# A change to a kernel

A Trainium2 kernel in Tile. Each change is traced through the code before it is run; then its result is given, and at the end why.

## The inputs

From the reference program:

~~~python
D_MODEL = 1024
BATCH = 1
SEQ = 2048
DEPTH = 1
GRID_W = 64
F32 = jnp.float32
EPS = 1e-6
HY_WIDTH = D_MODEL // 4
NA_HEAD_DIM = 64
NA_WIDTH = D_MODEL // 2
NA_HEADS = NA_WIDTH // NA_HEAD_DIM
POOL_WIDTH = D_MODEL // 4
POOL_WINDOWS = (2, 4, 8, 16)
POOL_GROUPS = len(POOL_WINDOWS)
POOL_GROUP_DIM = POOL_WIDTH // POOL_GROUPS
IN_WIDTH = 3 * HY_WIDTH + 3 * NA_WIDTH + POOL_WIDTH
SHORT_CONV = 3
FILTER_EMB = 33
FILTER_BANDS = (FILTER_EMB - 1) // 2
FILTER_HIDDEN = 64
DECAY_FAST = 0.3
DECAY_SLOW = 1.5
DECAY_TARGET = 1e-2
NA_KH_MAX = 8
NA_KW = 16
N_EXPERTS = 16
EC_CAPACITY = 2
EXPERT_FF = 2 * D_MODEL
kernel_name = 'hybrid_hyena_natten_pool_ecmoe_encoder'
_drawn_inputs = setup_inputs
def setup_inputs(seed: int = 0) -> dict:
    key = jax.random.key(seed)
    ks = jax.random.split(key, 24)
    n = lambda k, s, sc: jax.random.normal(k, s, F32) * sc
    gain = lambda k, s: 1.0 + 0.02 * jax.random.normal(k, s, F32)
    L_ = DEPTH
    return {
        'x': jax.random.normal(ks[0], (BATCH, SEQ, D_MODEL), F32),
        'norm1_g': gain(ks[1], (L_, D_MODEL)),
        'w_in': n(ks[2], (L_, D_MODEL, IN_WIDTH), D_MODEL ** -0.5),
        'hy_short_w': n(ks[3], (L_, SHORT_CONV, 3 * HY_WIDTH), SHORT_CONV ** -0.5),
        'hy_short_b': n(ks[4], (L_, 3 * HY_WIDTH), 0.02),
        'hy_f_w1': n(ks[5], (L_, FILTER_EMB, FILTER_HIDDEN), FILTER_EMB ** -0.5),
        'hy_f_b1': n(ks[6], (L_, FILTER_HIDDEN), 0.02),
        'hy_f_w2': n(ks[7], (L_, FILTER_HIDDEN, FILTER_HIDDEN), FILTER_HIDDEN ** -0.5),
        'hy_f_b2': n(ks[8], (L_, FILTER_HIDDEN), 0.02),
        'hy_f_wout': n(ks[9], (L_, FILTER_HIDDEN, 2 * HY_WIDTH), FILTER_HIDDEN ** -0.5),
        'hy_f_freq': gain(ks[10], (L_, FILTER_HIDDEN)),
        'hy_skip': n(ks[11], (L_, HY_WIDTH), 1.0),
        'na_rpb': n(ks[12], (L_, NA_HEADS, 2 * NA_KH_MAX - 1, 2 * NA_KW - 1), 0.02),
        'pool_w': n(ks[13], (L_, POOL_GROUPS, POOL_GROUP_DIM, POOL_GROUP_DIM), POOL_GROUP_DIM ** -0.5),
        'pool_scale': 1.0 + 0.1 * jax.random.normal(ks[14], (L_, POOL_WIDTH), F32),
        'mix_norm_g': gain(ks[15], (L_, D_MODEL)),
        'w_out': n(ks[16], (L_, D_MODEL, D_MODEL), D_MODEL ** -0.5),
        'norm2_g': gain(ks[17], (L_, D_MODEL)),
        'w_router': n(ks[18], (L_, D_MODEL, N_EXPERTS), D_MODEL ** -0.5),
        'w_gate': n(ks[19], (L_, N_EXPERTS, D_MODEL, EXPERT_FF), D_MODEL ** -0.5),
        'w_up': n(ks[20], (L_, N_EXPERTS, D_MODEL, EXPERT_FF), D_MODEL ** -0.5),
        'w_down': n(ks[21], (L_, N_EXPERTS, EXPERT_FF, D_MODEL), EXPERT_FF ** -0.5),
        'final_g': gain(ks[22], (D_MODEL,)),
    }
def setup_inputs(seed=0):
    import zlib
    import numpy as np
    out = dict(_drawn_inputs(seed))
    spreads = {}
    factors = {'hy_short_b': 3.504,
     'hy_f_b1': 3.81,
     'hy_f_b2': 3.735,
     'hy_f_freq': 4.953,
     'na_rpb': 4.748,
     'mix_norm_g': 3.292,
     'norm2_g': 4.972,
     'final_g': 2.827}
    for name, (base, spread) in spreads.items():
        noise = np.random.default_rng([zlib.crc32(name.encode()), seed]).standard_normal(out[name].shape)
        drawn = base * np.exp(spread * noise) if base else spread * noise
        out[name] = __import__('jax').numpy.asarray(drawn.astype(out[name].dtype))
    for name, factor in factors.items():
        out[name] = (out[name] * factor).astype(out[name].dtype)
    return out
~~~

## The kernel

This version passes the check below. Parts that the changes do not touch are left out, as marked.

~~~python
import contextlib
import itertools
import math
import numpy as np
import concourse.bass as bass
import concourse.tile as tile
from concourse import mybir
F = mybir.dt.float32
R = mybir.dt.float32r
BF = mybir.dt.bfloat16
I32 = mybir.dt.int32
U32 = mybir.dt.uint32
AF = mybir.ActivationFunctionType
OP = mybir.AluOpType
AX = mybir.AxisListType
PSUM = bass.MemoryType.PSUM
DRAM = bass.MemoryType.DRAM
L = 2048
D = 1024
EPS = 1e-6
NE = 16
CAP = 256
FF = 2048
BIG = 1.0e30
DIGITS = (4, 4, 4, 3)
MAGIC = 12582912.0
TWO_PI_BELOW = 6.283185
F1, F2, H1, HZ, HY = 0,0,0,0,0
def _parts(m):
    m = np.ascontiguousarray(m).astype(np.float32)
    h = ((m.view(np.uint32) + np.uint32(0x800)) & np.uint32(0xFFFFF000)).view(np.float32)
    return h, m - h
def _consts():
    c = {}
    c["ident"] = np.eye(128, dtype=np.float32)
    n1 = np.arange(128)
    n2 = np.arange(16)
    n = 16 * n1[:, None] + n2[None, :]
    j = np.arange(64)
    fwd = np.zeros((128, 16, 2, 64, 2))
    inv = np.zeros((64, 2, 16, 2, 128))
    for a in range(2):
        k1 = 2 * j + a
        th = 2.0 * np.pi * ((n[:, :, None] * k1[None, None, :]) % 4096) / 4096.0
        fwd[:, :, a, :, 0] = np.cos(th)
        fwd[:, :, a, :, 1] = -np.sin(th)
        tt = np.transpose(th, (2, 1, 0))
        inv[:, 0, :, a, :] = np.cos(tt) * (2.0 / 4096.0)
        inv[:, 1, :, a, :] = -np.sin(tt) * (2.0 / 4096.0)
    alt = 1.0 - 2.0 * (n1 % 2)
    fwd[:, :, 0, 0, 1] = alt[:, None]
    inv[0, 1, :, 0, :] = alt[None, :] * (2.0 / 4096.0)
    c["dft_f"] = np.stack(_parts(fwd.reshape(128, 16, 2, 128)), axis=2)
    c["dft_g"] = np.ascontiguousarray(fwd.reshape(128, 16, 2, 128)).astype(np.float32)
    c["dft_i"] = np.ascontiguousarray(inv.reshape(128, 16, 2, 128)).astype(np.float32)
    k2 = np.arange(16)
    ph = 2.0 * np.pi * ((n2[:, None] * k2[None, :]) % 16) / 16.0
    cs, sn = np.cos(ph), np.sin(ph)
    ph32 = 2.0 * np.pi * ((n2[:, None] * (1 + 2 * k2[None, :])) % 32) / 32.0
    c32, s32 = np.cos(ph32), np.sin(ph32)
    z = np.zeros((4, 2, 16, 2, 4, 16))
    iv = np.zeros((2, 4, 16, 4, 2, 16))
    for s in range(4):
        z[s, 0, :, 0, s, :] = cs
        z[s, 1, :, 0, s, :] = sn
        z[s, 0, :, 1, s, :] = -sn
        z[s, 1, :, 1, s, :] = cs
        iv[0, s, :, s, 0, :] = cs.T
        iv[1, s, :, s, 0, :] = -sn.T
        iv[0, s, :, s, 1, :] = sn.T
        iv[1, s, :, s, 1, :] = cs.T
    z0, iv0 = z.copy(), iv.copy()
    z0[0] = 0.0
# ... lines 74 to 108 left out
    edge = np.zeros((128, 2, 16), f32)
    for g, w in enumerate((2, 4, 8, 16)):
        rows = slice((g % 2) * 64, (g % 2) * 64 + 64)
        wr[rows, g // 2] = 1.0 / w
        for q in range(16):
            tt = q if q < 8 else L - 16 + q
            cnt = min(L, tt + w // 2) - max(0, tt - w // 2)
            edge[rows, g // 2, q] = f32(1.0) / f32(cnt)
    c["pool_e"] = np.concatenate([wr, edge.reshape(128, 32)], axis=1)
    p = np.arange(128)
    c["same_e"] = (p[:, None] % 16 == p[None, :] % 16).astype(f32)
    c["prev_e"] = ((p[:, None] % 16 == p[None, :] % 16) & (p[:, None] // 16 < p[None, :] // 16)).astype(f32)
    jt = np.array([[q * 4.0 ** (n - 1 - k) * 2.0 ** (-9 * ph) for q in range(4)]
                   for ph, n in enumerate(DIGITS) for k in range(n)], f32)
    c["search"] = np.tile(jt.reshape(1, -1), (128, 1))
    c["iota"] = np.tile(np.arange(256, dtype=f32)[None], (128, 1))
# ... lines 125 to 129 left out
def _layouts(a):
    f = np.zeros((128, 451), np.float32)
    f[0:33, 0:64] = a["hy_f_w1"][0]
    for h in range(2):
        r = slice(h * 64, h * 64 + 64)
        f[r, 64 + h * 64:128 + h * 64] = a["hy_f_w2"][0]
        f[r, 192:448] = a["hy_f_wout"][0][:, h * 256:h * 256 + 256]
        for q, n in enumerate(("hy_f_b1", "hy_f_b2", "hy_f_freq")):
            f[r, 448 + q] = a[n][0]
    g = np.zeros((128, 258), np.float32)
# ... lines 140 to 148 left out
    return {"par_f": f, "par_p": g, "par_h": h, "rpb_r": np.ascontiguousarray(rpb).reshape(120, 31)}
def _bc(ap, n, rows=128):
    return bass.AP(tensor=ap.tensor, offset=ap.offset, ap=[[0, rows], [1, n]])
class Trunk:
    def __init__(self, tc, i, o, c):
        self.tc, self.nc, self.i, self.o, self.c = tc, tc.nc, i, o, c
        self.n = 0
    def name(self, s):
        self.n += 1
        return f"{s}_{self.n}"
    def sb(self, pool, shape, tag, dt=F, bufs=None):
        kw = {} if bufs is None else {"bufs": bufs}
        return pool.tile(list(shape), dt, tag=tag, name=self.name(tag), **kw)
    def bank(self, tag, shape=(128, 512)):
        pool, bufs = self.psb[tag]
        return pool.tile(list(shape), F, tag=tag, name=self.name(tag), bufs=bufs)
    def rms(self, pool, ss, n, w):
        a = self.sb(pool, [128, w], f"rms_a{w}", bufs=2)
        self.nc.gpsimd.tensor_scalar(a, ss, 1.0 / n, EPS, op0=OP.mult, op1=OP.add)
        r = self.sb(pool, [128, w], f"rms_r{w}", bufs=2)
        self.nc.gpsimd.tensor_tensor(r, a, self.mhalf[:, 0:w], op=OP.pow)
        self.mark = self.nc.cur_bb.bb.instructions[-1]
        return r
    def split(self, hi, lo, src):
        self.nc.scalar.activation(hi, src, AF.Copy)
        self.nc.vector.tensor_tensor(lo, src, hi.bitcast(F), op=OP.subtract)
    def mm3(self, out, lh, ll, rh, rl, start, stop):
        mm = self.nc.tensor.matmul
        mm(out, lhsT=lh, rhs=rh, start=start, stop=False)
        mm(out, lhsT=lh, rhs=rl, start=False, stop=False)
        mm(out, lhsT=ll, rhs=rh, start=False, stop=stop)
    def prep(self, pool, early, chunk, out):
        nc = self.nc
        x = self.i["x"].rearrange("b s d -> (b s) d")
        th = self.sb(pool, [128, 8, 512], "hT_h", R, bufs=2)
        tl = self.sb(pool, [128, 8, 512], "hT_l", R, bufs=2)
        out[chunk] = th, tl
        for t in range(4):
            xt = self.sb(early, [128, D], "x0", bufs=4)
            nc.sync.dma_start(xt, x[(chunk * 4 + t) * 128:(chunk * 4 + t + 1) * 128])
            if chunk + t == 0:
                nc.sync.dma_start(self.g1, _bc(self.i["norm1_g"], D))
            sq = self.sb(pool, [128, D], "e2", BF, bufs=4)
            ss = self.sb(pool, [128, 1], "ss1", bufs=3)
            nc.scalar.activation(sq, xt, AF.Square, accum_out=ss)
            rs = self.rms(pool, ss, D, 1)
            nc.vector.scalar_tensor_tensor(xt, xt, rs, self.g1, op0=OP.mult, op1=OP.mult)
            for q in range(2):
                pt = self.bank("tp")
                for d in range(4):
                    dd = q * 4 + d
                    nc.tensor.transpose(pt[:, d * 128:(d + 1) * 128], xt[:, dd * 128:(dd + 1) * 128], self.ident)
                pv = pt.rearrange("p (d t) -> p d t", d=4)
                self.split(th[:, q * 4:q * 4 + 4, t * 128:(t + 1) * 128],
                           tl[:, q * 4:q * 4 + 4, t * 128:(t + 1) * 128], pv)
            yield
    def proj(self, pool, early):
        nc, i = self.nc, self.i
        w_in = i["w_in"][0].rearrange("(c p) n -> p c n", p=128)
        self.g1 = self.sb(early, [128, D], "g1", bufs=1)
        ht = {}
        for _ in self.prep(pool, early, 0, ht):
            pass
        groups = ((1, 2), (0, 9), (7, 8), (5, 6), (3, 4))
        for half, group in itertools.product(range(2), groups):
            if 3 in group:
                rows = slice(half * 16, half * 16 + 16)
                for k, (c0, k0, nk) in enumerate(self.CB):
                    nc.gpsimd.dma_start(self.Vc[k][rows], self.Vd.rearrange("(r c) n -> r c n", c=64)[rows, k0:k0 + nk])
            w = {}
            for s in group:
                wh, wl = [], []
                for q in range(2):
                    raw = self.sb(pool, [128, 4, 256], "w1_r", bufs=2)
                    nc.sync.dma_start(raw, w_in[:, q * 4:q * 4 + 4, s * 256:(s + 1) * 256])
                    h = self.sb(pool, [128, 4, 256], "w1_h", R, bufs=4)
                    l = self.sb(pool, [128, 4, 256], "w1_l", R, bufs=4)
                    self.split(h, l, raw)
                    wh += [h[:, d] for d in range(4)]
                    wl += [l[:, d] for d in range(4)]
                w[s] = wh, wl
            for ch in range(2):
                chunk = half * 2 + ch
                ahead = None
                if group == groups[-1] and chunk == 1 or group == groups[0] and ch == 0:
                    ahead = self.prep(pool, early, chunk + 1, ht)
                for s, m in itertools.product(group, range(2)):
                    if ahead:
                        next(ahead)
                    self.slab(pool, s, m, chunk, *w[s], *ht[chunk])
                    yield half, s
    def slab(self, pool, s, m, chunk, wh, wl, hh, hl):
        nc = self.nc
        pt = self.bank("mm")
        if s in (7, 8):
            for t2 in range(2):
                sl = slice((m * 2 + t2) * 128, (m * 2 + t2 + 1) * 128)
                for d in range(8):
                    self.mm3(pt[:, t2 * 256:(t2 + 1) * 256], hh[:, d, sl], hl[:, d, sl],
                             wh[d], wl[d], d == 0, d == 7)
            ev = self.sb(pool, [128, 2, 256], "e2", bufs=4)
            nc.scalar.activation(ev, pt.rearrange("p (a b) -> p a b", a=2), AF.Copy)
            t0 = (chunk * 4 + m * 2) * 128
            dst = self.Vd[t0:t0 + 256, (s - 7) * 256:(s - 6) * 256]
            nc.scalar.dma_start(dst.rearrange("(a p) n -> p a n", p=128), ev)
            return
        for d in range(8):
            self.mm3(pt, wh[d][:, m * 128:(m + 1) * 128], wl[d][:, m * 128:(m + 1) * 128],
                     hh[:, d, :], hl[:, d, :], d == 0, d == 7)
        tok = slice(chunk * 512, chunk * 512 + 512)
        if s in (3, 4):
            qh = self.sb(pool, [128, 4, 8, 16], "e2", R, bufs=4)
            ql = self.sb(pool, [128, 4, 8, 16], "e2", R, bufs=4)
            pv = pt.rearrange("p (r b c) -> p b r c", r=8, b=4)
            nc.scalar.activation(qh[:, 0:2], pv[:, 0:4:3], AF.Copy, scale=-0.125)
            nc.scalar.activation(qh[:, 2:4], pv[:, 1:3], AF.Copy, scale=-0.125)
            for k, b in enumerate(self.QB):
                nc.vector.scalar_tensor_tensor(ql[:, k], pv[:, b], -0.125, qh[:, k].bitcast(F),
                                               op0=OP.mult, op1=OP.subtract)
            r0 = (s - 3) * 256 + m * 128
            for eng, dst, src in ((nc.scalar, self.QHd, qh), (nc.gpsimd, self.QLd, ql)):
                eng.dma_start(dst[r0:r0 + 128, tok].bitcast(F), src.rearrange("p b r c -> p (b r c)").bitcast(F))
        elif s in (5, 6):
            kh = self.sb(pool, [128, 512], "e2", R, bufs=4)
            kl = self.sb(pool, [128, 512], "e2", R, bufs=4)
            self.split(kh, kl, pt)
            r0 = (s - 5) * 256 + m * 128
            nc.scalar.dma_start(self.KHd[r0:r0 + 128, tok].bitcast(F), kh.bitcast(F))
            nc.gpsimd.dma_start(self.KLd[r0:r0 + 128, tok].bitcast(F), kl.bitcast(F))
        else:
            ev = self.sb(pool, [128, 512], "e2", bufs=4)
            nc.scalar.activation(ev, pt, AF.Copy)
            r0 = (s if s < 3 else 3) * 256 + m * 128
            nc.scalar.dma_start(self.Ud[r0:r0 + 128, tok], ev)
    def filt(self, pool):
        nc, i, c = self.nc, self.i, self.c
        sb = lambda shape, tag, dt=F, bufs=1: self.sb(pool, shape, tag, dt, bufs)
        t2 = lambda shape=(128, 512), dt=F: sb(shape, "t2", dt, 8)
        t4 = lambda shape, dt=F: sb(shape, "t4", dt, 5)
        pf = sb([128, 451], "f_par")
        nc.gpsimd.dma_start(pf, c["par_f"])
        if HZ + HY + F2 < 3:
            nc.gpsimd.dma_start(self.d3, c["dft_3"])
        if HZ + HY + F2 > 0:
            nc.gpsimd.dma_start(self.d2.bitcast(F), c["dft_2"])
        w1, w2, wo = pf[0:33, 0:64], pf[:, 64:192], pf[:, 192:448]
# ... lines 295 to 297 left out
        def sine(out, src, b):
            u, k, r = t2(), t2(), t2()
            nc.vector.tensor_scalar(u, src, par[:, b:b + 1], par[:, 3:4], op0=OP.add, op1=OP.mult)
            nc.vector.tensor_scalar(k, u, MAGIC, None, op0=OP.add)
            nc.vector.scalar_tensor_tensor(r, k, MAGIC, u, op0=OP.subtract, op1=OP.subtract, reverse1=True)
            nc.scalar.activation(out, r, AF.Sin, scale=TWO_PI_BELOW)
        hid = sb([128, L], "f_hid")
        for b in range(4):
            fe = t4([33, 2, 512])
            nc.gpsimd.dma_start(fe, c["feat"][:, :, b * 512:(b + 1) * 512])
            p1 = self.bank("fl")
# ... lines 309 to 317 left out
        for q in range(8):
            n0 = 2 * q
            dec = t4([128, 2, 2, 256])
            nc.gpsimd.dma_start(dec, c["decay"][:, n0:n0 + 2])
            if F1:
                fm = sb([128, 2, 2, 2, 128], "f_dft", R, 2)
                nc.gpsimd.dma_start(fm.bitcast(F), c["dft_f"][:, n0:n0 + 2])
# ... lines 325 to 329 left out
                pf = self.bank("fl", (128, 2, 256))
                for e in range(2):
                    nc.tensor.matmul(pf[:, e, :], lhsT=hv[h * 64:h * 64 + 64, n0 + e, :], rhs=wo[h * 64:h * 64 + 64, :],
                                     start=True, stop=True)
                f = t2((128, 2, 256))
                nc.vector.tensor_tensor(f, pf, dec[:, :, h, :], op=OP.mult)
                fb.append(f)
            for a in range(2):
                eo, eh = t2((128, 2, 256), R), t2((128, 2, 256), R) if F1 else None
                nc.gpsimd.tensor_tensor(eo.bitcast(F), fb[0], fb[1], op=OP.subtract if a else OP.add)
                if F1:
                    self.split(eh, eo, eo.bitcast(F))
                pa = self.bank("tp", (128, 2, 256))
                for e in range(2):
                    if F1:
                        self.mm3(pa[:, e, :], fm[:, e, 0, a, :], fm[:, e, 1, a, :], eh[:, e, :], eo[:, e, :], True, True)
                    else:
                        nc.tensor.matmul(pa[:, e, :], lhsT=fm[:, e, a, :], rhs=eo[:, e, :].bitcast(F), start=True, stop=True)
                self.to_groups(t2((128, 2, 256)), self.Fd, a, n0, pa)
            yield
        for g4 in range(8):
            at, ah = t4([128, 4, 256], R), t4([128, 4, 256], R) if F2 else None
            nc.gpsimd.dma_start(at.bitcast(F), self.Fd[g4 * 4:g4 * 4 + 4].rearrange("g p n -> p g n"))
            if F2:
                self.split(ah, at, at.bitcast(F))
            ht = t4([128, 4, 256])
            for g2 in range(2):
                ph = self.bank("fl", (128, 2, 256))
                for e in range(2):
                    k, x = g2 * 2 + e, 0 if g4 + g2 + e else 2
                    if F2:
                        self.mm3(ph[:, e, :], self.d2[:, 0, x], self.d2[:, 1, x], ah[:, k, :], at[:, k, :], True, True)
                    else:
                        nc.tensor.matmul(ph[:, e, :], lhsT=self.d3[:, x], rhs=at[:, k, :].bitcast(F), start=True, stop=True)
                nc.scalar.activation(ht[:, g2 * 2:g2 * 2 + 2, :], ph, AF.Copy)
            nc.scalar.dma_start(self.Hd[g4 * 4:g4 * 4 + 4].rearrange("g p n -> p g n"), ht)
            yield
    def to_groups(self, ev, dst, a, n0, pa):
        self.nc.scalar.activation(ev, pa, AF.Copy)
        v = dst.rearrange("(a g) (r n) c -> a (g r) n c", a=2, n=16)
        self.nc.scalar.dma_start(v[a, :, n0:n0 + 2, :], ev)
    def hyena(self, pool):
        nc, i, c = self.nc, self.i, self.c
        sb = lambda shape, tag, dt=F, bufs=1: self.sb(pool, shape, tag, dt, bufs)
        t2 = lambda dt=F: sb([128, 2, 256], "t2", dt, 8)
        t4 = lambda shape, dt=F: sb(shape, "t4", dt, 5)
        ph = sb([128, 26], "hy_par")
        nc.gpsimd.dma_start(ph, c["par_h"])
        sw = ph[:, 0:18].rearrange("p (t k) -> p t k", k=3)
        sbias, skip = ph[:, 18:24], ph[:, 24:26]
        N = 1024
        def conv(t, y, part):
            u = t4([128, N + 2])
            a = part * N
            lo, hi = max(a - 1, 0), min(a + N + 1, L)
            if part == 0:
                nc.gpsimd.memset(u[:, 0:1], 0.0)
            else:
                nc.gpsimd.memset(u[:, N + 1:N + 2], 0.0)
            nc.gpsimd.dma_start(u[:, lo - a + 1:hi - a + 1], self.Ud[t * 128:(t + 1) * 128, lo:hi])
            nc.scalar.activation(y, u[:, 1:N + 1], AF.Identity, scale=sw[:, t, 1:2], bias=sbias[:, t:t + 1])
            nc.vector.scalar_tensor_tensor(y, u[:, 0:N], sw[:, t, 0:1], y, op0=OP.mult, op1=OP.add)
            nc.vector.scalar_tensor_tensor(y, u[:, 2:N + 2], sw[:, t, 2:3], y, op0=OP.mult, op1=OP.add)
        zs = [sb([128, L], f"hy_z{h}") for h in range(2)]
        for h in range(2):
            z = zs[h]
            for part in range(2):
                zp = z[:, part * N:part * N + N]
                x1 = t4([128, N])
                conv(2 + h, x1, part)
                conv(4 + h, zp, part)
                nc.gpsimd.tensor_tensor(zp, zp, x1, op=OP.mult)
                yield
        for q in range(8):
            n0 = 2 * q
            if H1:
                fm = sb([128, 2, 2, 2, 128], "f_dft", R, 2)
                nc.gpsimd.dma_start(fm.bitcast(F), c["dft_f"][:, n0:n0 + 2])
            else:
                fm = sb([128, 2, 2, 128], "f_dft", F, 2)
                nc.gpsimd.dma_start(fm, c["dft_g"][:, n0:n0 + 2])
            pt = self.bank("tp", (128, 2, 2, 128))
            for e in range(2):
                for h in range(2):
                    nc.tensor.transpose(pt[:, e, h, :], zs[h].rearrange("p (a b) -> p b a", b=16)[:, n0 + e, :], self.ident)
            if H1:
                zh, zl = t2(R), t2(R)
                self.split(zh, zl, pt.rearrange("p e h c -> p e (h c)"))
            else:
                zh = t2()
                nc.scalar.activation(zh, pt.rearrange("p e h c -> p e (h c)"), AF.Copy)
            for a in range(2):
                pa = self.bank("tp", (128, 2, 256))
                for e in range(2):
                    if H1:
                        self.mm3(pa[:, e, :], fm[:, e, 0, a, :], fm[:, e, 1, a, :], zh[:, e, :], zl[:, e, :], True, True)
                    else:
# ... lines 427 to 429 left out
        for g4 in range(8):
            gr = slice(g4 * 4, g4 * 4 + 4)
            at, ah = t4([128, 4, 256], R), t4([128, 4, 256], R) if HZ else None
            nc.gpsimd.dma_start(at.bitcast(F), self.Zd[gr].rearrange("g p n -> p g n"))
            if HZ:
                self.split(ah, at, at.bitcast(F))
            h1 = t4([128, 4, 256])
            h2 = t4([128, 4, 256])
            src = self.Hd[gr].rearrange("g p n -> p g n")
            nc.sync.dma_start(h1[0:64], src[0:64])
# ... lines 440 to 451 left out
            for g2 in range(2):
                gs = slice(g2 * 2, g2 * 2 + 2)
                first = [g4 * 4 + g2 * 2 + e == 0 for e in range(2)]
                pz = self.bank("fl", (128, 2, 256))
                for e in range(2):
                    k, x = g2 * 2 + e, 2 if first[e] else 0
                    if HZ:
                        self.mm3(pz[:, e, :], self.d2[:, 0, x], self.d2[:, 1, x], ah[:, k, :], at[:, k, :], True, True)
                    else:
                        nc.tensor.matmul(pz[:, e, :], lhsT=self.d3[:, x], rhs=at[:, k, :].bitcast(F), start=True, stop=True)
                y, y1, yh = t2(R), t2(), t2(R) if HY else None
                yf = y.bitcast(F)
                nc.vector.tensor_tensor(yf, pz, h1[:, gs], op=OP.mult)
                for q in range(2):
                    i0, o0 = slice(q * 64, q * 64 + 64), slice(64 - q * 64, 128 - q * 64)
                    nc.vector.tensor_tensor(y1[o0], pz[i0], h2[i0, gs], op=OP.mult)
                nc.vector.scalar_tensor_tensor(yf, y1, self.sign, yf, op0=OP.mult, op1=OP.add)
                if HY:
                    self.split(yh, y, yf)
                pb = self.bank("tp", (128, 2, 256))
                for e in range(2):
                    x = 3 if first[e] else 1
                    if HY:
                        self.mm3(pb[:, e, :], self.d2[:, 0, x], self.d2[:, 1, x], yh[:, e, :], y[:, e, :], True, True)
                    else:
# ... lines 477 to 489 left out
        for q in range(8):
            gi = sb([128, 2, 2, 128], "f_dft", F, 2)
            nc.gpsimd.dma_start(gi, c["dft_i"][:, q * 2:q * 2 + 2])
            bt = t4([128, 2, 2, 256])
            nc.gpsimd.dma_start(bt, bv[:, :, q * 2:q * 2 + 2, :])
            py = self.bank("fl", (128, 2, 2, 128))
# ... lines 496 to 509 left out
    def pooling(self, pool):
        nc, i, c = self.nc, self.i, self.c
        sb = lambda shape, tag, dt=F, bufs=1: self.sb(pool, shape, tag, dt, bufs)
        t4 = lambda shape: sb(shape, "po4", F, 3)
        pp_ = sb([128, 258], "po_par")
        nc.gpsimd.dma_start(pp_, c["par_p"])
# ... lines 516 to 521 left out
        N = 512
        W = N + 16
        add = lambda o, a, b: nc.vector.tensor_tensor(o, a, b, op=OP.add)
        for q in range(4):
            for h in range(2):
                u = t4([128, W])
                lo, hi = max(q * N - 8, 0), min(q * N + N + 8, L)
                if q == 0:
# ... lines 530 to 532 left out
                nc.gpsimd.dma_start(u[:, lo - q * N + 8:hi - q * N + 8], self.Ud[768 + h * 128:768 + (h + 1) * 128, lo:hi])
                a = t4([128, W])
                b = t4([128, W])
                add(a[:, 1:W], u[:, 0:W - 1], u[:, 1:W])
                if h == 0:
# ... lines 538 to 557 left out
    QB = (0, 3, 1, 2)
    CB = ((0, 0, 24), (16, 8, 32), (32, 24, 32), (48, 40, 24))
    RB = ((0, 0, 11), (8, 4, 15), (16, 12, 15), (24, 20, 12))
    def bias_tables(self, pool):
        nc = self.nc
        big = self.sb(pool, [128, 704], "t4", bufs=5)
        nc.gpsimd.memset(big, BIG)
        neg = self.sb(pool, [120, 31], "b_n")
# ... lines 566 to 568 left out
        cols = (((0, 9, 8, 0, 0, 1), (9, 7, 7, -1, 8, 0)), ((0, 16, 16, -1, 8, 0),), ((0, 9, 8, -1, 8, 0), (9, 7, 0, 0, 9, 1)))
        for k, cb in enumerate((0, 1, 3)):
            nk = self.CB[cb][2]
            nc.sync.dma_start(self.Cd[k].rearrange("q (x r) c -> (q x) (r c)", x=8), big[:, 0:15 * nk])
            yield
            for h in range(2):
                dst = self.Ce[k].rearrange("v q (x r) -> (v q x) r", x=4)[h * 512:h * 512 + 512]
                nc.sync.dma_start(dst.rearrange("(p x) r -> p x r", x=4),
                                  big[:, None, 0:22 * nk].to_broadcast([128, 4, 22 * nk]))
                yield
        for k, cb in enumerate((0, 1, 3)):
            nk = self.CB[cb][2]
            dst, src = self.Cd[k], self.Nd
            for q0, n, w, ws, d, ds in cols[k]:
                nc.sync.dma_start(
                    bass.AP(tensor=dst.tensor, offset=dst.offset + q0 * 120 * nk + w, ap=[[120 * nk + ws, n], [nk, 120], [1, 16]]),
                    bass.AP(tensor=src.tensor, offset=src.offset + d, ap=[[ds, n], [31, 120], [1, 16]]))
            yield
        for k, cb in enumerate((0, 1, 3)):
            nk = self.CB[cb][2]
            src = self.Cd[k]
            nc.sync.dma_start(self.Ce[k][:, :, 28 * nk:60 * nk],
                              bass.AP(tensor=src.tensor, offset=src.offset, ap=[[4 * nk, 8], [60 * nk, 32], [1, 32 * nk]]))
            yield
    def load_bias(self, tb, hg, rb, cb):
        k = (0, 1, 1, 2)[cb]
        row = 4 * self.CB[cb][2]
        src = self.Ce[k]
        parts = (((0, 4, 0, 1, 4, 0, 0, 11), (4, 4, 4, 0, 4, 1, 0, 15)), ((0, 4, 4, 0, 0, 1, 0, 15),), (),
                 ((5, 3, 5, 1, 7, 0, 3, 12),))[rb]
        for q0, n, v, vs, a, as_, d, nr in parts:
            self.nc.sync.dma_start(
                tb[q0 * 16:(q0 + n) * 16, d * row:(d + nr) * row],
                bass.AP(tensor=src.tensor, offset=src.offset + (v * 32 + hg) * 22 * row + a * row,
                        ap=[[vs * 32 * 22 * row + as_ * row, n], [44 * row, 16], [1, nr * row]]))
    def attention(self, kpool, get_pool):
        nc = self.nc
        kb = lambda shape, tag, dt=F, bufs=1: self.sb(kpool, shape, tag, dt, bufs)
        sb = lambda shape, tag, dt=F, bufs=1: self.sb(pool, shape, tag, dt, bufs)
        units = [(hg, rb, g) for hg in range(2) for rb in range(4) for g in range(2)]
        pool = None
# ... lines 610 to 613 left out
        def chunks_of(rb, wide):
            nkr, nkc = self.RB[rb][2], 32 if wide else 24
            rc = 5 if nkr == 15 and not wide else 4
            chunks = [(x, min(rc, nkr - x)) for x in range(0, nkr, rc)]
            full = sum(n == rc for x, n in chunks)
            parts = [(0, full, rc * nkc)]
            if full < len(chunks):
                parts.append((full, len(chunks), chunks[-1][1] * nkc))
            return chunks, parts
        def load(u):
            hg, rb, g = units[u]
            _, k0, nkr = self.RB[rb]
            src = lambda d, a, b: d[hg * 256:hg * 256 + 256].rearrange("(h p) t -> p h t", p=64)[:, :, a:b].bitcast(F)
            k = None
            if g == 0:
                k = kb([128, 4, 960], "at_k", R, 2)
                have = 0
                if rb:
                    _, p0, pn = self.RB[rb - 1]
                    have = (p0 + pn - k0) * 64
                    nc.gpsimd.tensor_copy(k[:, :, 0:have], keys[0][:, :, (k0 - p0) * 64:pn * 64])
                keys[0] = k
                for half, d in ((0, self.KHd), (1, self.KLd)):
                    nc.sync.dma_start(k[half * 64:half * 64 + 64, :, have:nkr * 64].bitcast(F),
                                      src(d, k0 * 64 + have, (k0 + nkr) * 64))
            q1 = kb([128, 4, 256], "at_q1", R, 2)
            q2 = low[u % 2]
# ... lines 641 to 643 left out
            for cb in (1,) if g else (0, 3):
                if rb == 0:
                    bias[cb] = kb([128, 60 * self.CB[cb][2]], f"at_t{cb}")
                self.load_bias(bias[cb], hg, rb, cb)
            return k, q1, q2
        def load_values(u):
            hg, rb, g = units[u]
            k0 = self.RB[rb][1]
            chunks, parts = chunks_of(rb, g)
            vs = []
            for cb in self.QB[g * 2:g * 2 + 2]:
                nkc = self.CB[cb][2]
                src = self.Vc[cb].rearrange("r c n -> (r c) n")[:, hg * 256:hg * 256 + 256]
                values = lambda t0, n, p: src[t0:t0 + n * p].rearrange("(i p) n -> p i n", p=p)
                if g:
                    if rb == 0:
                        wide[cb] = sb([128, 8, 256], f"at_vw{cb}")
                        nc.sync.dma_start(wide[cb], values(0, 8, 128))
                    v = wide[cb][:, k0 // 4:min(k0 // 4 + 4, 8)]
                else:
                    v = sb([128, 3, 256], "at_v", F, 2)
# ... lines 665 to 750 left out
        sb = lambda shape, tag, dt=F, bufs=1: self.sb(pool, shape, tag, dt, bufs)
# ... lines 752 to 773 left out
        sb = lambda shape, tag, dt=F, bufs=bufs: self.sb(pool, shape, tag, dt, bufs)
# ... lines 775 to 805 left out
        sb = lambda shape, tag, dt=F, bufs=1: self.sb(pool, shape, tag, dt, bufs)
# ... lines 807 to 891 left out
    def top_tokens(self, pool):
        nc = self.nc
        sb = lambda shape, tag, dt=F, bufs=1: self.sb(pool, shape, tag, dt, bufs)
        same, prev = self.masks
        jt = self.jt
        aff = self.pa[:, 0:256].bitcast(I32)
        def digits(ph):
            raw = sb([128, 256], "tk_raw", I32, 1)
            low = 30 - 2 * sum(DIGITS[:ph + 1])
            nc.vector.tensor_scalar(raw, aff, low, (1 << 2 * DIGITS[ph]) - 1, op0=OP.logical_shift_right, op1=OP.bitwise_and)
            yield
            d = sb([128, 256], "tk_d", BF, 2)
            nc.vector.tensor_scalar(d, raw, 2.0 ** (-9 * ph), None, op0=OP.mult)
            part.append(d)
            yield
# ... lines 907 to 909 left out
        r = 0
        for ph, n in enumerate(DIGITS):
            if ph == 0:
                v = part[0]
# ... lines 914 to 954 left out
        part = []
        for k, m in enumerate((gt, eq)):
            run = sb([128, 256], f"tk_run{k}")
            nc.vector.tensor_tensor_scan(run, m, zero, off[:, k:k + 1], op0=OP.add, op1=OP.add)
# ... lines 959 to 966 left out
    def experts(self, pool):
        nc, i = self.nc, self.i
        sb = lambda shape, tag, dt=F, bufs=1: self.sb(pool, shape, tag, dt, bufs)
        wg = i["w_gate"][0].rearrange("e (c p) n -> e p c n", p=128)
        wu = i["w_up"][0].rearrange("e (c p) n -> e p c n", p=128)
# ... lines 972 to 983 left out
        def weights(src):
            raw = sb(list(src.shape), "mo_raw", F, 3)
            nc.sync.dma_start(raw, src)
            h = sb(list(src.shape), "mo_wh", R, 3)
            l = sb(list(src.shape), "mo_wl", R, 3)
            self.split(h, l, raw)
            return h, l
# ... lines 991 to 1014 left out
        def lookahead(e):
# ... lines 1016 to 1019 left out
            for h in range(2):
                for q in range(2):
                    pt = self.bank("tp", (128, 4, 128))
                    for d in range(4):
                        dd = q * 4 + d
                        nc.tensor.transpose(pt[:, d, :], xg[h][:, dd * 128:(dd + 1) * 128], self.ident)
                    sl = (slice(None), slice(q * 4, q * 4 + 4), slice(h * 128, h * 128 + 128))
                    self.split(xh[sl], xl[sl], pt)
                    self.first = nc.cur_bb.bb.instructions[-1]
# ... lines 1029 to 1034 left out
        for e in range(NE):
# ... lines 1036 to 1038 left out
            for f in range(8):
                if e == 0 and f == 1:
                    late.close()
                    late.enter_context(self.tc.issue_after(first))
                if e == 1 and f == 0:
                    late.close()
                acc = []
                for src in (wg, wu):
                    w, wlo = weights(src[e, :, :, f * 256:f * 256 + 256])
                    pt = self.bank("mm", (128, 2, 256))
                    for m in range(2):
                        ms = slice(m * 128, m * 128 + 128)
                        for d in range(8):
                            self.mm3(pt[:, m, :], w[:, d, ms], wlo[:, d, ms], xh[:, d, :], xl[:, d, :], d == 0, d == 7)
# ... lines 1053 to 1056 left out
                self.split(hh[:, f * 2:f * 2 + 2], hl[:, f * 2:f * 2 + 2], s)
                if f == 3 and e + 1 < NE:
                    nxt = lookahead(e + 1)
            po = [[self.bank("mm") for n in range(2)] for h in range(2)]
            for u in range(8):
                w, wlo = weights(wd[e, :, u * 2:u * 2 + 2, :])
                for h in range(2):
                    for n in range(2):
                        for d in range(2):
                            dd = u * 2 + d
                            ts = slice(h * 128, h * 128 + 128)
                            ns = slice(n * 512, n * 512 + 512)
                            self.mm3(po[h][n], hh[:, dd, ts], hl[:, dd, ts], w[:, d, ns], wlo[:, d, ns], dd == 0, dd == 15)
            last = e == NE - 1
            if last:
                self.final_all(pool, gf, out)
            for h in range(2):
                off = bass.IndirectOffsetOnAxis(ap=idx[:, h:h + 1].bitcast(U32), axis=0)
                y = sb([128, D], "mo_y", F, 2)
                if not last:
                    for n in range(2):
                        nc.scalar.activation(y[:, n * 512:n * 512 + 512], po[h][n], AF.Copy, scale=gate[:, h:h + 1])
                    nc.gpsimd.indirect_dma_start(out=self.Acc, out_offset=off, in_=y, in_offset=None, compute_op=OP.add)
                else:
                    xa = sb([128, D], "mo_xa", F, 2)
                    nc.gpsimd.indirect_dma_start(out=xa, out_offset=None, in_=self.Acc, in_offset=off)
                    for n in range(2):
                        ns = slice(n * 512, n * 512 + 512)
                        nc.vector.scalar_tensor_tensor(xa[:, ns], po[h][n], gate[:, h:h + 1], xa[:, ns],
                                                       op0=OP.mult, op1=OP.add)
                    self.final_norm(pool, y, xa, gf)
                    nc.gpsimd.indirect_dma_start(out=out, out_offset=off, in_=y, in_offset=None)
    def final_norm(self, pool, y, x, gf):
        ss = self.sb(pool, [128, 1], "fn_ss", bufs=2)
        self.nc.scalar.activation(y, x, AF.Square, accum_out=ss)
        rs = self.rms(pool, ss, D, 1)
        self.nc.vector.scalar_tensor_tensor(y, x, rs, gf, op0=OP.mult, op1=OP.mult)
    def final_all(self, pool, gf, out):
        for t in range(16):
            rows = slice(t * 128, t * 128 + 128)
            x = self.sb(pool, [128, D], "mo_xa", bufs=2)
            self.nc.sync.dma_start(x, self.Acc[rows])
            y = self.sb(pool, [128, D], "mo_y", bufs=2)
            self.final_norm(pool, y, x, gf)
            self.nc.sync.dma_start(out[rows], y)
    def run(self, stages=("all",), dbg=None):
        tc, nc = self.tc, self.nc
        from contextlib import ExitStack
        with ExitStack() as st:
            pool = lambda name, **k: st.enter_context(tc.tile_pool(name=name, bufs=1, **k))
            dr = pool("dram", space=DRAM)
            cp = pool("consts")
            dt = lambda n, s, d=F: dr.tile(list(s), d, name=n)
            self.Ud = dt("Ud", [1024, L])
            self.Vd = dt("Vd", [L, 512])
            self.Vc = [dt(f"Vc{k}", [32, cb[2], 512]) for k, cb in enumerate(self.CB)]
            self.QHd, self.QLd, self.KHd, self.KLd = [dt(n, [512, L], R) for n in ("QHd", "QLd", "KHd", "KLd")]
            self.Fd, self.Hd, self.Zd, self.Bd = [dt(n, [32, 128, 256]) for n in ("Fd", "Hd", "Zd", "Bd")]
# ... lines 1115 to 1117 left out
            self.mixers = ((self.Yhd, 0, 2), (self.Yad, 2, 4), (self.Ypd, 6, 2))
            self.Cd = [dt(f"Cd{k}", [16, 120, n]) for k, n in enumerate((24, 32, 24))]
            self.Nd = dt("Nd", [120, 31])
            self.Acc = dt("Acc", [L, D])
            self.Hr = dt("Hr", [L, D + NE])
            self.ident = cp.tile([128, 128], F, name="ident")
            nc.sync.dma_start(self.ident, self.c["ident"])
            self.ones = cp.tile([128, 1], F, name="ones")
            nc.vector.memset(self.ones, 1.0)
            self.mhalf = cp.tile([128, 16], F, name="mhalf")
            nc.vector.memset(self.mhalf, -0.5)
            self.sign = cp.tile([128, 1], F, name="sign")
            nc.gpsimd.memset(self.sign[0:64], -1.0)
            nc.gpsimd.memset(self.sign[64:128], 1.0)
            self.Ce = [dt(f"Ce{k}", [8, 32, 88 * n]) for k, n in enumerate((24, 32, 24))]
            def psum(name, **bufs):
                p = tc.alloc_tile_pool(name=name, bufs=1, space=PSUM, reuse_waits="tile")
                self.psb.update({k: (p, v) for k, v in bufs.items()})
                return p
            def sbuf(name, side):
                return tc.alloc_tile_pool(name=name, bufs=1, side=side, reuse_waits="tile")
            def steps(gen, n=None):
                for _ in gen:
                    if n is not None:
                        n -= 1
                        if n == 0:
                            return True
                return False
            self.psb = {}
            left, right = "left", "right"
            psf = psum("psum_f", fl=2)
            psa = psum("psum_a", mm=3, tp=3)
            proj = sbuf("proj", left)
            fpool = sbuf("filt", right)
            if HZ + HY + F2 < 3:
                self.d3 = self.sb(proj, [128, 4, 128], "d3")
            if HZ + HY + F2 > 0:
                self.d2 = self.sb(proj, [128, 2, 4, 128], "d2", R)
            side, bias = self.filt(fpool), self.bias_tables(fpool)
            mark = kpool = hy = None
            n = 0
            for half, s in self.proj(proj, fpool):
                n += 1
                if not half:
                    mark = mark or self.mark
                    with tc.issue_after(mark):
                        steps(side, 1)
                        if n > 10 and n % 2 == 0:
                            steps(bias, 1)
                    continue
                if hy is None and s == 0:
                    steps(side)
                    steps(bias)
                    fpool.release()
                    hpool = sbuf("hyena", right)
                    hy, side = self.hyena(hpool), self.pooling(hpool)
                    n = 0
                if hy is not None and kpool is None:
                    n += 1
                    if n > 8:
                        steps(side, 1)
                    if not steps(hy, 3):
                        steps(side)
                        hpool.release()
                        kpool = sbuf("attnk", right)
            psa.release()
            psf.release()
            psa = psum("psum_b", s=3, tp=3, o=2)
            pools = {}
            def left_pools():
                proj.release()
                pools["wo"] = sbuf("wo", left)
                pools["early"] = sbuf("early", left)
                pools["attn"] = sbuf("attn", left)
                return pools["attn"]
            at = self.attention(kpool, left_pools)
            n = 0
            for _ in at:
                n += 1
                if n == 2:
                    wo = self.load_wo(pools["wo"])
                elif n > 9:
                    with tc.issue_after(self.mark_act), tc.issue_after(self.mark_dve):
                        if n % 6 == 0:
                            steps(wo, 1)
                        if n == 108:
                            ready = self.mix(pools["early"], 0)
            steps(wo)
            psa.release()
            kpool.release()
            pools["attn"].release()
            psa = psum("psum_c", mm=4, tp=2, s=1, o=1)
            tpool = sbuf("topk", right)
            self.jt = self.sb(tpool, [128, sum(DIGITS), 4], "search")
            nc.scalar.dma_start(self.jt, self.c["search"].rearrange("p (r q) -> p r q", q=4))
            self.slot = self.sb(tpool, [128, 256], "slot")
            self.masks = []
            for n in ("same_e", "prev_e"):
                raw = self.sb(tpool, [128, 128], "tk_raw", bufs=1)
                nc.scalar.dma_start(raw, self.c[n])
                m = self.sb(tpool, [128, 128], n, BF)
                nc.vector.tensor_copy(m, raw)
                self.masks.append(m)
            opool = sbuf("outp", right)
            self.out_proj(opool, ready)
            opool.release()
            pools["early"].release()
            pools["wo"].release()
            self.top_tokens(tpool)
            psa.release()
            psa = psum("psum_d", mm=6, tp=2)
# ... lines 1229 to 1233 left out
_INS = ["x", "norm1_g", "w_in", "hy_short_w", "hy_short_b", "hy_f_w1", "hy_f_b1", "hy_f_w2", "hy_f_b2",
        "hy_f_wout", "hy_f_freq", "hy_skip", "na_rpb", "pool_w", "pool_scale", "mix_norm_g", "w_out",
        "norm2_g", "w_router", "w_gate", "w_up", "w_down", "final_g"]
def kernel(**inputs):
# ... lines 1238 to 1242 left out
    for n in _INS:
        a = np.ascontiguousarray(inputs[n])
        arrays[f"in_{n}"] = a
        i[n] = nc.dram_tensor(f"in_{n}", a.shape, mybir.dt.from_np(a.dtype), kind="ExternalInput").ap()
    arrays.update({f"c_{n}": a for n, a in (_consts() | _layouts(inputs)).items()})
    for n in [n[2:] for n in arrays if n.startswith("c_")]:
        a = arrays[f"c_{n}"]
        c[n] = nc.dram_tensor(f"c_{n}", a.shape, mybir.dt.from_np(a.dtype), kind="ExternalInput").ap()
    o = nc.dram_tensor("out_0", (1, L, D), F, kind="ExternalOutput").ap()
# ... lines 1252 to 1256 left out
~~~

## The check

Each version is built for the chip and then run in the instruction-level simulator with its race detector on. The run must end, and the outputs must be finite and agree with the reference within bounds. A version can fail by a data race, a semaphore race, a deadlock, NaN or inf, wrong values, a read of memory that it has not written, or a refusal by the build. The simulator fills memory that was never written with NaN and refuses most reads of bytes that still belong to an earlier tile. Tile gives a tile its slot at its first write; tiles of one tag take their slots in the order in which the code first writes them, while other ready work may be reordered; a deadlock over slots is found when the kernel is built.

## Change 1, to the kernel above

~~~diff
--- before.py
+++ after.py
@@ -25,7 +25,7 @@
 DIGITS = (4, 4, 4, 3)
 MAGIC = 12582912.0
 TWO_PI_BELOW = 6.283185
-F1, F2, H1, HZ, HY = 0,0,0,0,0
+F1, F2, H1, HZ, HY = 0, 0, 0, 0, 0
 def _parts(m):
     m = np.ascontiguousarray(m).astype(np.float32)
     h = ((m.view(np.uint32) + np.uint32(0x800)) & np.uint32(0xFFFFF000)).view(np.float32)
@@ -211,10 +211,8 @@
             pass
         groups = ((1, 2), (0, 9), (7, 8), (5, 6), (3, 4))
         for half, group in itertools.product(range(2), groups):
-            if 3 in group:
-                rows = slice(half * 16, half * 16 + 16)
-                for k, (c0, k0, nk) in enumerate(self.CB):
-                    nc.gpsimd.dma_start(self.Vc[k][rows], self.Vd.rearrange("(r c) n -> r c n", c=64)[rows, k0:k0 + nk])
+            if 3 in group and not half:
+                self.copy_values(half)
             w = {}
             for s in group:
                 wh, wl = [], []
@@ -237,6 +235,10 @@
                         next(ahead)
                     self.slab(pool, s, m, chunk, *w[s], *ht[chunk])
                     yield half, s
+    def copy_values(self, half):
+        rows = slice(half * 16, half * 16 + 16)
+        for k, (c0, k0, nk) in enumerate(self.CB):
+            self.nc.gpsimd.dma_start(self.Vc[k][rows], self.Vd.rearrange("(r c) n -> r c n", c=64)[rows, k0:k0 + nk])
     def slab(self, pool, s, m, chunk, wh, wl, hh, hl):
         nc = self.nc
         pt = self.bank("mm")
@@ -372,7 +374,7 @@
         nc, i, c = self.nc, self.i, self.c
         sb = lambda shape, tag, dt=F, bufs=1: self.sb(pool, shape, tag, dt, bufs)
         t2 = lambda dt=F: sb([128, 2, 256], "t2", dt, 8)
-        t4 = lambda shape, dt=F: sb(shape, "t4", dt, 5)
+        t4 = lambda shape, dt=F: sb(shape, "t4", dt, 6)
         ph = sb([128, 26], "hy_par")
         nc.gpsimd.dma_start(ph, c["par_h"])
         sw = ph[:, 0:18].rearrange("p (t k) -> p t k", k=3)
@@ -1176,10 +1178,11 @@
                     n += 1
                     if n > 8:
                         steps(side, 1)
-                    if not steps(hy, 3):
+                    if not steps(hy, 4):
                         steps(side)
                         hpool.release()
                         kpool = sbuf("attnk", right)
+            self.copy_values(1)
             psa.release()
             psf.release()
             psa = psum("psum_b", s=3, tp=3, o=2)
~~~

### Trace

**Step 1. The hunks in order.**
1. The constants line gets spaces only; all five stay 0.
2. In `proj`, the inline Vd-to-Vc copy under `if 3 in group` becomes `self.copy_values(half)`, run only for half 0.
3. A new method `copy_values` holds the same four gpsimd DMAs (DRAM tiles Vd, Vc[0..3]).
4. In `hyena`, tag `t4` gets 6 slots instead of 5 in the `hyena` SBUF pool.
5. In `run`, `steps(hy, 3)` becomes `steps(hy, 4)`. After the loop over `self.proj`, `self.copy_values(1)` is added before `psa.release()`.

**Step 2. Constants.** `0, 0, 0, 0, 0` unpacks to the same names. `HZ + HY + F2 < 3` still makes `d3`, and the `HZ + HY + F2 > 0` branch still skips `d2`. Nothing moves.

**Step 3. The half 0 copy.** Groups run (1,2), (0,9), (7,8), (5,6), (3,4). Only the last contains 3, so the copy is traced once, when half is 0. Its rows are 0:16 of the `(r c)` view, tokens 0 to 1023. Slabs 7 and 8 of chunks 0 and 1 wrote them: `t0 = (chunk * 4 + m * 2) * 128` gives 0, 256, 512, 768, each 256 rows, over both 256-column halves. The same bytes are copied from the same place as before.

**Step 4. The half 1 copy.** Does anything read rows 16:32 of Vc before the new place? The printed reader is `load_values`, through `self.Vc[cb]`, inside `attention`. `at = self.attention(...)` is made after the loop and first advanced by `for _ in at`, below `self.copy_values(1)`. Slabs 7 and 8 of chunks 2 and 3 write tokens 1024 to 2047, in the third group of half 1, traced well before. Rows 16:32 times 64 are those tokens. Column cuts by `CB`: 0:24, 8:40, 24:56, 40:64, with widths 24, 32, 32, 24 that match `Vc{k}` shapes `[32, cb[2], 512]`. Both sides are Tile DRAM tiles from pool `dr`, so Vd write to Vc copy and Vc copy to attention load are tracked RAW pairs, with semaphores generated by Tile. Names: `self.CB` is a class attribute, `self.Vd` and `self.Vc` are set in `run`, and `self.nc` exists. Closed.

**Step 5. Neighbours of the moved DMAs.** The copy, on the gpsimd queue, is traced after the `KLd` and `QLd` stores. The Trainium skill's DMA page says that DMAs on one queue are not ordered by completion, but these touch different DRAM tensors, and the dependent loads wait on the copy itself. It needs only Vd data already produced by proj's scalar DMAs, and no later instruction is its input, so no wait cycle forms. No semaphore is written by hand, and no manual wait belonged to the removed block.

**Step 6. The extra `t4` slot.** The largest printed tile is `u`, 1026 fp32 = 4104 bytes, so growth is about 4.1 KiB. Printed hyena tags: t2 8 x 2 = 16 KiB, t4 about 25, hy_z 16, f_dft 2 x 2 = 4, po4 3 x 2.1 = 6.3, parameters about 1; near 68 KiB. The proj pool beside it: hT 64, w1_r 8, w1_h and w1_l 32, e2 8, d3 2; 114 KiB. About 182 KiB, near 199 with the hidden tags, against 208 usable. The margin is above 5 KiB. A sixth slot only removes waits on first writes; every printed `t4` of `hyena` goes through the one lambda, so the count is consistent.

**Step 7. How far the generators run.** Does `hyena` or `pooling` now read `Ud` before its writer has been traced? `hy` starts after the first slab with s == 0 in half 1, with n = 0 and then n = 1 in that trip. The slabs written before trip n are: 1 (s0 m0 c2), 2 (s0 m1 c2), 3 and 4 (s9 c2), 5 (s0 m0 c3), 6 (s0 m1 c3), 7 (s9 m0 c3), 8 (s9 m1 c3).

**Step 8. First reads.** Trip 1 runs `conv(2 + h)` and `conv(4 + h)`: Ud rows 256 to 767, from slabs 1 and 2, all written in the group before. These are the four yields of the first phase, all consumed at n = 1.

**Step 9. Rows 0 to 255 (t = 0, 1).** The DFT phase appears to give 8 yields, the `g4` loop 8: 4 + 8 + 8 = 20. Five calls of 4 reach yield 20 at trip 5, so code behind the `g4` loop first runs at trip 6, when s0 m1 c3 is already written. The t = 0, 1 reads and the yields of those loops lie in lines left out (427-429, 477-489, 496-509). Printed `g4` code reads no Ud, so if the reads follow the loop they are exactly in time, with no trip to spare.

**Step 10. Pooling.** It reads rows 768 to 1023 up to L, complete only at trip 8. The single step stands under the guard `n > 8`, but `steps(side)` in the exhausted branch has no guard. With one yield per `q` in the last loop the total is 28. Calls 1 to 7 take 28 yields and return True, since `n == 0` returns inside the loop; call 8 finds the generator ended and drains pooling at n = 8, after s9 m1 c3. A total of 27 or less would drain at trip 7 and read unwritten tokens 1536 up. The printed loops suggest at least 28; the hidden yields decide it.

**Step 11. Pool lifetime.** The exhausted branch is taken within the 32 remaining trips, so `hpool.release()` and `kpool` still happen before attention. Pooling, all of it, is traced before the release. `d3` in the left pool lives until `left_pools`. Tags `tp` and `fl` are written and evacuated within a body in the printed code, so running four bodies per trip rather than three leaves no bank held open.

**Step 12. Weighing.** No certain fault is found. The riskiest new access is pooling's load of Ud rows 896 to 1023 at n = 8. It is closed by `self.slab(...)` standing before `yield half, s`, given 28 yields or more. Second is the t = 0, 1 read at trip 6. If either count were short, a read of unwritten DRAM would come first. The forecast is that the version passes, with the hidden yield counts as the remaining doubt.

Verdict before the run: it passes the check (chance of passing: 83 in 100).

### Result

The version passed the check.

## Why change 1 passed

A near version produced NaN or inf:

~~~text
NonfiniteError: Vd_61 has 147456 nan elements, 75%
~~~

From that version to this one:

~~~diff
--- before.py
+++ after.py
@@ -1181,7 +1181,7 @@
                     if not steps(hy, 4):
                         steps(side)
-                        self.copy_values(1)
                         hpool.release()
                         kpool = sbuf("attnk", right)
+            self.copy_values(1)
             psa.release()
             psf.release()
~~~

The new line most exposed is `self.copy_values(1)`, because Tile orders a read only behind writes traced before it. Rows 16:32 of `Vc` hold tokens 1024 to 2047, which slabs 7 and 8 store to `Vd` in the third group of half 1. Standing after the `self.proj` loop, the call follows all eight of those slabs and precedes `at = self.attention(...)`. In the original kernel, `if 3 in group` gave the same protection.

The near version calls it in the branch taken when `hy` ends. The message fits that place: 147456 at 75% means a read of 196608 = 16 x 24 x 512 elements, the first `CB` cut. Each slab fills 256 tokens x 256 columns, one eighth of half 1. The written 25% is therefore two slabs, 7 with m 0 and 1 in chunk 2, so the branch was taken at trip 10, with six slabs still to come.

The deciding rule comes from the code and the message: a read traced before its writer gets no dependence on it, and the simulator fills unwritten memory with NaN. The link to trip 10 is derived, not printed.

On a chip. No chip run of this version is shown, and a pass in the simulator leaves that open.

The trace in hindsight. The forecast was right. Step 4 decided it: slabs 7 and 8 of half 1 are traced before the copy, the attention reads after it.

Step 10 is false in "call 8 finds the generator ended and drains pooling at n = 8": the near run puts the end at call 10, so `hyena` gives 36 to 39 yields, not 28. Step 12 repeats it in "at n = 8"; the first pooling step comes from `n > 8`, at trip 5, as `n` grows by 2 per trip.

Steps 9 and 10 rested on left-out yields and guessed one per loop trip. The result settles that neither the t = 0, 1 read nor pooling outran its writers. No second fault was named.

To carry over. When a DRAM copy moves relative to interleaved generators, list which slabs are traced before the new call and check that they cover every row and column it reads.
